# A change to a kernel

A Trainium2 kernel in raw Bass. Each change is traced through the code before it is run; then its result is given, and at the end why.

## The inputs

From the reference program:

~~~python
D_MODEL = 1024
BATCH = 1
SEQ = 512
DEPTH = 1
CHUNK = 64
EPS = 1e-6
ROPE_THETA = 10000.0
N_BRANCH = 3
D_BRANCH = 1024
MLSTM_HEADS = 4
MLSTM_HD = 256
D_MLSTM = MLSTM_HEADS * MLSTM_HD
CONV_W = 4
MLSTM_F_BIAS = 3.0
DSA_HEADS = 8
DSA_HD = 128
D_DSA = DSA_HEADS * DSA_HD
IDX_HEADS = 8
IDX_HD = 64
DSA_TOPK = 256
Q_BLOCK = 128
N_MEM = 256
MEM_HEADS = 4
MEM_HD = 256
D_MEM = MEM_HEADS * MEM_HD
SPLITS = (2 * D_MLSTM, D_MLSTM, 2 * MLSTM_HEADS, D_MLSTM, D_MLSTM,
          D_DSA, D_DSA, D_DSA, D_DSA, IDX_HEADS * IDX_HD, IDX_HD, IDX_HEADS,
          D_MEM, D_MEM, N_BRANCH * D_MODEL)
D_IN = (2 * D_MLSTM + D_MLSTM + 2 * MLSTM_HEADS + D_MLSTM + D_MLSTM
        + 4 * D_DSA + IDX_HEADS * IDX_HD + IDX_HD + IDX_HEADS
        + 2 * D_MEM + N_BRANCH * D_MODEL)
kernel_name = 'hybrid_mlstm_dsa_memxattn_block'
_drawn_inputs = setup_inputs
def setup_inputs(seed: int = 0) -> dict:
    key = jax.random.key(seed)
    ks = jax.random.split(key, 18)
    f32 = jnp.float32
    nrm = lambda k, shape, scale: jax.random.normal(k, shape, f32) * scale
    gain = lambda k, shape: 1.0 + 0.02 * jax.random.normal(k, shape, f32)
    x = jax.random.normal(ks[0], (BATCH, SEQ, D_MODEL), f32)
    mem = jax.random.normal(ks[1], (BATCH, N_MEM, D_MODEL), f32)
    offsets = jax.random.randint(ks[2], (BATCH, 1), 0, 1024, dtype=jnp.int32)
    positions = offsets + jnp.arange(SEQ, dtype=jnp.int32)[None, :]
    gate_off = jnp.array([0.0, MLSTM_F_BIAS], f32)[None, :, None]
    return {
        'x': x,
        'mem': mem,
        'positions': positions,
        'norm_g': gain(ks[3], (DEPTH, D_MODEL)),
        'mem_norm_g': gain(ks[4], (DEPTH, D_MODEL)),
        'w_in': nrm(ks[5], (DEPTH, D_MODEL, D_IN), D_MODEL ** -0.5),
        'conv_w': nrm(ks[6], (DEPTH, CONV_W, 2 * D_MLSTM), CONV_W ** -0.5),
        'conv_b': nrm(ks[7], (DEPTH, 2 * D_MLSTM), 0.01),
        'mlstm_gate_b': gate_off + nrm(ks[8], (DEPTH, 2, MLSTM_HEADS), 0.1),
        'mlstm_norm_g': gain(ks[9], (DEPTH, MLSTM_HEADS, MLSTM_HD)),
        'dsa_q_norm_g': gain(ks[10], (DEPTH, DSA_HD)),
        'dsa_k_norm_g': gain(ks[11], (DEPTH, DSA_HD)),
        'mem_q_norm_g': gain(ks[12], (DEPTH, MEM_HD)),
        'mem_k_norm_g': gain(ks[13], (DEPTH, MEM_HD)),
        'w_mem_kv': nrm(ks[14], (DEPTH, D_MODEL, 2 * D_MEM), D_MODEL ** -0.5),
        'w_branch': nrm(ks[15], (DEPTH, N_BRANCH, D_BRANCH, D_MODEL), D_BRANCH ** -0.5),
        'w_out': nrm(ks[16], (DEPTH, D_MODEL, D_MODEL), D_MODEL ** -0.5),
    }
def setup_inputs(seed=0):
    import zlib
    import numpy as np
    out = dict(_drawn_inputs(seed))
    spreads = {}
    factors = {'norm_g': 6.448,
     'mem_norm_g': 8.0,
     'conv_b': 8.0,
     'mlstm_norm_g': 8.0,
     'dsa_q_norm_g': 8.0,
     'dsa_k_norm_g': 8.0,
     'mem_q_norm_g': 8.0,
     'mem_k_norm_g': 8.0}
    for name, (base, spread) in spreads.items():
        noise = np.random.default_rng([zlib.crc32(name.encode()), seed]).standard_normal(out[name].shape)
        drawn = base * np.exp(spread * noise) if base else spread * noise
        out[name] = __import__('jax').numpy.asarray(drawn.astype(out[name].dtype))
    for name, factor in factors.items():
        out[name] = (out[name] * factor).astype(out[name].dtype)
    return out
~~~

## The kernel

This version passes the check below. Parts that the changes do not touch are left out, as marked.

~~~python
from contextlib import ExitStack
import numpy as np
import concourse.bass as bass
from concourse import mybir
F32 = mybir.dt.float32
F32R = mybir.dt.float32r
I32 = mybir.dt.int32
ALU = mybir.AluOpType
ACT = mybir.ActivationFunctionType
AX = mybir.AxisListType.X
P = 128
S = 512
D = 1024
TT = S // P
KT = D // P
KH = KT // 2
MEM = 256
MT = MEM // P
# ... lines 19 to 24 stand in the diff
M_HEADS, M_HD = 4, 256
TOPK = 128
EPS = 1e-6
# ... lines 28 to 66 left out
KV_PANEL, IDX_PANEL = (0, 1, 2, 4), 3
# ... lines 68 to 71 left out
MS = _plan.take(M_HEADS, 2 * M_HEADS, (M_HEADS,) * 4)
BS = _plan.take(2 * B_HEADS, 6 * B_HEADS, (2 * B_HEADS, 2 * B_HEADS, 2 * B_HEADS, B_HEADS))
AS = _plan.take(3 * A_HEADS, 5 * A_HEADS, (3 * A_HEADS,) * 4)
GB = _plan.take(4, 8, (4,) * 4)
GA = _plan.take(4, 8, (4,) * 4)
# ... lines 77 to 79 left out
        self.eng, self.sem, self.n, self.turn, self.base, self.per = eng, sem, 0, None, 0, 0
# ... lines 81 to 89 left out
        self.turn, self.per, self.base, self.entered = turn, per, self.n - first * per, self.n
# ... lines 91 to 94 left out
        self.turn = None
def hybrid_block(nc, x, mem, positions, norm_g, mem_norm_g, w_in, conv_w, conv_b, mlstm_gate_b,
# ... lines 97 to 99 left out
    with ctx:
        def sb(name, shape, dt=F32):
            return ctx.enter_context(nc.sbuf_tensor(name, shape, dt))
        def sem(name):
            return ctx.enter_context(nc.semaphore(name))
        hT_hi = sb("hT_hi", [P, KT, S], F32R)
        hT_lo = sb("hT_lo", [P, KT, S], F32R)
        w_raw = sb("w_raw", [P, 2, KH, S])
        w_hi = sb("w_hi", [P, 2, KH, S], F32R)
        w_lo = sb("w_lo", [P, 2, KH, S], F32R)
        y_hi = sb("y_hi", [P, KT, S], F32R)
        y_lo = sb("y_lo", [P, KT, S], F32R)
        yF = sb("yF", [P, KT * S])
        merged = sb("merged", [P, KT * S])
        ident = sb("ident", [P, P])
# ... lines 115 to 118 left out
        cols = sb("cols", [P, 92])
# ... lines 120 to 124 left out
        arena = sb("arena", [P, 9216])
        maxrow = sig[0:A_HEADS, 1, :]
        small = sb("small", [P, 192])
# ... lines 128 to 135 stand in the diff
        vec_rows = arena[0:92, 5 * D:5 * D + P]
        gain_rows = arena[:, 7 * D + P:7 * D + 3 * P]
        y_flat = [y[:, :, :].rearrange("p k n -> p (k n)") for y in (y_hi, y_lo)]
        memT_hi, memT_lo = [y[:, 0:KT * MEM].rearrange("p (k n) -> p k n", k=KT) for y in y_flat]
        idx2_hi, idx2_lo = [y[:, KT * MEM:KT * (MEM + I_COLS)].rearrange("p (k n) -> p k n", k=KT) for y in y_flat]
# ... lines 141 to 157 left out
        km_junk = arena[:, 5632:5888]
        kiF = arena[0:I_COLS, 8 * D + 512:9 * D]
        km_raw = merged[:, 2048:4096]
        rows = merged[0:A_HEADS, 0:2048].rearrange("p (r n) -> p r n", r=4)
        kmT = arena[:, 0:2048].rearrange("p (h n) -> p h n", h=M_HEADS)
        vm = arena[:, 2048:4096].rearrange("p (m n) -> p m n", m=MT)
# ... lines 164 to 187 left out
        xss, xrs = small[:, 8:14], small[:, 14:20]
        kss, krs = small[:, 20:28], small[:, 28:36]
# ... lines 190 to 201 left out
        a_den, a_ri, a_ss, a_s = (small2[:, 30 + 4 * j:34 + 4 * j] for j in range(4))
        scratch = small2[0:1, 48:52]
# ... lines 204 to 213 stand in the diff
        w_first_hi, w_first_lo = sem("w_first_hi"), sem("w_first_lo")
        idx2_hi_done, idx2_lo_done = sem("idx2_hi_done"), sem("idx2_lo_done")
        proj_done = [sem(f"proj_done{b}") for b in range(4)]
        bank_empty = [sem(f"bank_empty{b}") for b in range(4)]
        dve_step, act_step, pool_step = sem("dve_step"), sem("act_step"), sem("pool_step")
        consts = sem("consts")
        x_ssq, x_var, x_rstd, x_scaled = sem("x_ssq"), sem("x_var"), sem("x_rstd"), sem("x_scaled")
        x_turned, xT_hi, xT_lo = sem("x_turned"), sem("xT_hi"), sem("xT_lo")
# ... lines 222 to 231 left out
        km_squared, km_var, km_rstd, km_normed = (sem("km_squared"), sem("km_var"),
                                                             sem("km_rstd"), sem("km_normed"))
# ... lines 234 to 237 left out
        m_scaled, m_pturned, m_pcopied, m_vcopied, m_out, m_y = (sem("m_scaled"), sem("m_pturned"), sem("m_pcopied"),
# ... lines 239 to 250 left out
                                                sem("a_ozd"))
        g_merged, ones_set = sem("g_merged"), sem("ones_set")
# ... lines 253 to 258 stand in the diff
        wb = [w_branch[0, j] for j in range(3)]
        def turns_of(eng, steps, n, per, body):
# ... lines 261 to 269 left out
        def _(sp):
            def load(p, parts):
                for kh in range(2):
                    sp.wait_ge(w_lo_done, p * 2 + (kh - 1))
                    at = 0
                    for w, c0, n in parts:
                        sp.dma_start(w_raw[:, kh, :, at:at + n], w_cols(w, kh * KH, c0, n)).then_inc(w_landed[kh], 16)
                        at += n
            def load_half(p, w, c0, kh):
                sp.wait_ge(w_lo_done, p * 2 + kh - 1)
                sp.dma_start(w_raw[:, kh], w_cols(w, kh * KH, c0, 512)).then_inc(w_landed[kh], 16)
# ... lines 281 to 294 stand in the diff
                sp.dma_start(idx2_raw, w_idx2).then_inc(idx2_landed, 16)
                sp.dma_start(vec_rows[0:64, :], conv_w[0].rearrange("j (b n) -> (j b) n", n=P)).then_inc(vec_landed, 16)
                sp.dma_start(vec_rows[64:80, :], conv_b[0].rearrange("(b n) -> b n", n=P)).then_inc(vec_landed, 16)
                sp.dma_start(vec_rows[80:88, :], mlstm_norm_g[0].rearrange("h (b n) -> (h b) n", n=P)).then_inc(vec_landed, 16)
                sp.dma_start(vec_rows[88:90, :], mem_q_norm_g[0].rearrange("(b n) -> b n", n=P)).then_inc(vec_landed, 16)
                sp.dma_start(vec_rows[90:92, :], mem_k_norm_g[0].rearrange("(b n) -> b n", n=P)).then_inc(vec_landed, 16)
# ... lines 301 to 307 stand in the diff
                load(h + MS[0], [(wi, h * M_HD + C_QM, M_HD), (wi, h * M_HD + C_ZM, M_HD)])
            with sp.Fori(0, B_HEADS) as h:
                load(h * 2 + BS[0], [(wi, h * P + (C_QB + c * D), P) for c in range(3)])
                load(h * 2 + (BS[0] + 1), [(wi, h * P + C_ZB, P), (wi, h * P + (C_GATE + 2 * D), P), (wb[2], h * P, P)])
# ... lines 312 to 320 left out
            for t in range(TT):
                sp.dma_start(x_in[:, t], x[0, t * P:(t + 1) * P, :]).then_inc(x_again, 16)
            with sp.Fori(0, 2) as c:
                load(c + OUT[0], [(wo, c * 512, 512)])
            for c in range(2):
                for t in range(TT):
                    sp.wait_ge(bank_empty[t], OUT[2][t] + c + 1)
                    sp.dma_start(out[0, t * P:(t + 1) * P, c * 512:(c + 1) * 512],
                                 x_in[:, t, c * 512:(c + 1) * 512]).then_inc(out_sent, 16)
            sp.wait_ge(out_sent, 16 * 2 * TT)
        @block.tensor
        def _(pe):
# ... lines 333 to 343 stand in the diff
                return ins
            def panel(p, blocks, hooks=None):
                hooks = hooks or {}
                slot = 0
                for kh in range(2):
                    pe.wait_ge(w_lo_done, p * 2 + (kh + 1))
                    for n, (b, used, lhs, rhs, width, before) in enumerate(blocks):
# ... lines 351 to 361 left out
                        elif n == len(blocks) - 1:
                            ins.then_inc(w_used, 1)
# ... lines 364 to 367 left out
            def tokens(pair, t):
                return lambda kh: [lambda k, k0, w=w: w[:, k0 + k, t * P:(t + 1) * P] for w in pair]
            def all_tokens(pair):
                return lambda kh: [lambda k, k0, w=w: w[:, k0 + k, :] for w in pair]
            hT, yT = (hT_hi, hT_lo), (y_hi, y_lo)
# ... lines 373 to 387 stand in the diff
                pe.wait_ge(xT_lo, 9)
                turn(att[2][:, 0:92], vec_rows, ident[0:92, 0:92]).then_inc(vec_turned, 1)
            def ki_transposes():
                pe.wait_ge(bank_empty[NARROW_BANK], 2)
                pe.wait_ge(xT_lo, 10)
# ... lines 393 to 424 left out
            def logit(u):
# ... lines 426 to 434 left out
                mm(att[u % 3][:, 0:n], q, idxT[6][:, 0:n], start=True, stop=False)
                mm(att[u % 3][:, 0:n], q, idxT[7][:, 0:n], start=False, stop=True).then_inc(logits, 1)
# ... lines 437 to 446 stand in the diff
                        for hook in hooks.get(slot, ()):
                            hook()
                        b = 2 * (i % 2) + m
# ... lines 450 to 480 stand in the diff
                pe.wait_ge(xT_lo, 11 + kh)
                ins = products(banks[NARROW_BANK][0:I_COLS, :],
                               [lambda k, k0, w=w: w[:, k0 + k, :] for w in (idx2_hi, idx2_lo)],
                               all_tokens(hT)(kh), kh * KH, kh == 0, kh == 1)
# ... lines 485 to 632 left out
            def a_numerators(h):
                pe.wait_ge(a_atd, h * 4 + 4)
                if isinstance(h, int) and h == 0:
                    pe.wait_ge(ones_set, 1)
                pe.wait_ge(bank_empty[3], h * 3 + (AS[2][3] + 3))
                for t in range(TT):
                    for s in range(t + 1):
                        c = st_off(s) + (t - s) * P
                        ins = mm(att[t][:, 0:A_HD + 1], a_at[:, c:c + P], a_v[:, s, :], start=(s == 0), stop=(s == t))
                    ins.then_inc(a_num, 1)
            def a_turn_h(h):
                pe.wait_ge(a_hnd, h * 4 + 4)
                for e in range(2):
                    for t in range(TT):
                        ins = turn(att[e][:, t * P:(t + 1) * P], a_hn[:, t, e * P:(e + 1) * P], ident[:, :])
                    ins.then_inc(a_turned, 1)
# ... lines 649 to 662 left out
                                            for t in range(TT)])
            def a_spread_max_of(h):
# ... lines 665 to 680 stand in the diff
        @block.scalar
        def _(act):
            A_ = nc.scalar.activation
            steps = Steps(act, act_step)
            def split_hi(p, kh, loads, n, before=None):
                act.wait_ge(w_landed[kh], loads * 16)
                if kh == 1 and before is not None:
                    act.wait_ge(proj_done[before[0]], before[1])
                elif kh == 0 and not (isinstance(p, int) and p == 0):
                    act.wait_ge(w_used, p)
                A_(w_hi[:, kh, :, 0:n], w_raw[:, kh, :, 0:n], ACT.Copy).then_inc(w_hi_done, 1)
            def split_y(src, tiles=range(KT)):
# ... lines 693 to 774 stand in the diff
                    .then_inc(q_high, 1)
            def idx_copy(f):
                n = (2, 3, 4, 5, 6, 7, 0, 1)[f]
                act.wait_ge(idx_turned, n + 1)
                A_(idxT[f], att[(3, 0, 3, 3, 3, 3, 1, 2)[f]][:, :], ACT.Copy).then_inc(idx_copied, 1)
            act.wait_ge(proj_done[NARROW_BANK], 2)
            A_(kiF, banks[NARROW_BANK][0:I_COLS, :], ACT.Copy).then_inc(bank_empty[NARROW_BANK], 1)
# ... lines 782 to 791 left out
            def relus(lo, hi):
                for u in range(lo, hi):
# ... lines 794 to 797 left out
                    A_(relu[:, u % 2, 0:(t + 1) * P], att[u % 3][:, 0:(t + 1) * P], ACT.Relu,
                       scale=I_HD ** -0.5).then_inc(relued, 1)
# ... lines 800 to 833 left out
            def m_evac(h, first):
                for e in range(2):
                    act.wait_ge(proj_done[e], h + (MS[2][e] + 1))
                    if first and e == 0:
                        act.wait_ge(vec_copied, 2)
                        act.wait_ge(km_var, 1)
                    A_(m_qT[:, e, :], banks[e][:, :], ACT.Copy, scale=gqk[:, e:e + 1])
                    ins = A_(m_sq[:, e, :], banks[e][:, :], ACT.Square)
                    ins.then_inc(bank_empty[e], 1)
                for e in range(2):
                    b = 2 + e
                    act.wait_ge(proj_done[b], h + (MS[2][b] + 1))
                    if not first and e == 0:
                        act.wait_ge(m_y, h * 2)
                    A_(m_zs[:, e, :], banks[b][:, :], ACT.Silu).then_inc(bank_empty[b], 1)
            def m_body(h, first, last):
                p = h + MS[0]
                split_hi(p, 1, h * 2 + (MS[1] + 2), 512, (3, h + MS[2][3]))
                if first:
                    for g in range(M_HEADS):
                        act.wait_ge(km_turned, g + 1)
                        A_(kmT[:, g, :], att[g][:, :], ACT.Copy).then_inc(km_ready, 1)
# ... lines 856 to 869 stand in the diff
                    if t == 0:
                        act.wait_ge(b_bias, h + 1)
                    s_t = score[:, off(t):off(t + 1)]
                    A_(s_t, s_t, ACT.Exp, bias=nb[:, t:t + 1], scale=m_ps[:, t:t + 1],
                       accum_out=rsum[:, t:t + 1]).then_inc(b_exp, 1)
            def b_raw_copies(h, first):
                for t in range(TT):
                    act.wait_ge(proj_done[t], h * (2, 2, 2, 1)[t] + (BS[2][t] + 1))
                    if t == 0:
                        if first:
                            act.wait_ge(m_out, 2 * M_HEADS)
# ... lines 881 to 886 stand in the diff
                if first:
                    m_exps(M_HEADS - 1)
                else:
                    b_exps(h - 1)
                split_hi(p + 1, 0, h * 6 + (BS[1] + 6), 384)
# ... lines 892 to 900 stand in the diff
                    split_hi(p + 2, 0, h * 6 + (BS[1] + 9), 384)
                act.wait_ge(proj_done[0], h * 2 + (BS[2][0] + 2))
                if not first:
                    act.wait_ge(b_y, h)
                A_(b_zs, banks[0][:, :], ACT.Silu).then_inc(bank_empty[0], 1)
                act.wait_ge(proj_done[1], h * 2 + (BS[2][1] + 2))
                if not first:
                    act.wait_ge(bank_empty[2], h * 2 + BS[2][2])
                A_(sig[:, 0], banks[1][:, :], ACT.Sigmoid).then_inc(bank_empty[1], 1)
# ... lines 910 to 912 left out
            def a_norm(h):
                act.wait_ge(a_rinv, h + 1)
                for t in range(TT):
                    ins = A_(a_hn[:, t, :], att[t][:, 0:A_HD], ACT.Square, scale=a_ri[:, t:t + 1],
                             accum_out=a_ss[:, t:t + 1])
# ... lines 918 to 999 left out
        def _(dve):
# ... lines 1001 to 1003 left out
            def split_lo(p, kh, n):
                dve.wait_ge(w_hi_done, p * 2 + (kh + 1))
                V.tensor_tensor(w_lo[:, kh, :, 0:n], w_raw[:, kh, :, 0:n], w_hi[:, kh, :, 0:n].bitcast(F32),
                                ALU.subtract).then_inc(w_lo_done, 1)
            def split_y(src, times, tiles=range(KT)):
                for k in tiles:
                    dve.wait_ge(ys_hi, (times - 1) * KT + k + 1)
                    V.tensor_tensor(y_lo[:, k, :], src[:, k * S:(k + 1) * S], y_hi[:, k, :].bitcast(F32),
# ... lines 1012 to 1088 stand in the diff
            dve.wait_ge(vec_copied, 1)
            V.tensor_tensor(gqk[:, :], cols[:, 88:90], cols[:, 90:92], ALU.mult).then_inc(vec_copied, 1)
# ... lines 1091 to 1097 left out
            for part in (TWO_PI_HI, TWO_PI_MID, TWO_PI_LO):
                then(V.scalar_tensor_tensor(ang, turns, -part, ang, ALU.mult, ALU.add))
            then(V.tensor_scalar(turns, ang, float(np.pi / 2), float(-2 * np.pi), ALU.is_gt, ALU.mult))
            then(V.scalar_tensor_tensor(turns, ang, float(np.pi / 2), turns, ALU.add, ALU.add))
# ... lines 1102 to 1111 stand in the diff
                    V.tensor_copy(src32[:, :, half * 32:(half + 1) * 32],
                                  src.rearrange("p t (i two) -> p t i two", two=2)[:, :, :, 0]).then_inc(tabs32, 1)
            def rotate(a, b, src, cos, sin, heads):
                cb = cos.unsqueeze(1).to_broadcast([P, heads, I_HD])
# ... lines 1116 to 1167 left out
            def sums(lo, hi):
                for u in range(lo, hi):
# ... lines 1170 to 1175 left out
                    else:
                        V.scalar_tensor_tensor(acc, r, wi8[:, t, h:h + 1], acc, ALU.mult, ALU.add).then_inc(summed, 1)
# ... lines 1178 to 1180 left out
            rotate_keys()
            gate_in()
# ... lines 1183 to 1190 stand in the diff
            split_lo(KV_PANEL[3], 1, 512)
            q_lows(2)
            sums(4, 14)
            split_lo(MS[0], 0, 512)
# ... lines 1195 to 1198 left out
            def top_round(t):
                row = score[:, off(t):off(t + 1)]
                held()
                then(V.max(top8, row))
                held()
                then(V.match_replace(row, top8, row, TAKEN))
# ... lines 1205 to 1227 left out
            def m_rest(h):
                dve.wait_ge(bank_empty[3], h + (MS[2][3] + 1))
                for e in range(2):
                    dve.wait_ge(m_out, h * 2 + (e + 1))
                    V.tensor_tensor(yF[:, bass.ds(h * (2 * S) + e * S, S)], att[1 + e][:, :], m_zs[:, e, :],
                                    ALU.mult).then_inc(m_y, 1)
            def m_body(h, first, last):
                p = h + MS[0]
                split_lo(p, 1, 512)
                if first:
                    gate_scans()
                else:
# ... lines 1240 to 1246 stand in the diff
                    m_scale_p(h - 1)
                    m_probs(h - 1)
                split_lo(p + 1, 0, 384 if last else 512)
# ... lines 1250 to 1304 left out
            def b_body(h, first, last):
# ... lines 1306 to 1312 left out
                if first:
                    m_scale_p(M_HEADS - 1)
# ... lines 1315 to 1341 stand in the diff
                for b in range(4):
                    dve.wait_ge(proj_done[b], h * 3 + (AS[2][b] + 1))
# ... lines 1344 to 1454 left out
        def _(pool):
# ... lines 1456 to 1508 left out
def kernel(**inputs):
# ... lines 1510 to 1515 left out
    half = B_HD // 2
# ... lines 1517 to 1527 left out
~~~

## The check

Each version is built for the chip and then run in the instruction-level simulator with its race detector on. The run must end, and the outputs must be finite and agree with the reference within bounds. A version can fail by a data race, a semaphore race, a deadlock, NaN or inf, wrong values, a read of memory that it has not written, or a refusal by the build. The simulator fills memory that was never written with NaN and refuses most reads of bytes that still belong to an earlier tile.

## Change 1, to the kernel above

~~~diff
--- before.py
+++ after.py
@@ -19,6 +19,9 @@
 CONV = 4
 X_TILES = (1, 2, 3, 0)
 TURN_BANK = (0, 1, 0, 1, 2, 3, 0, 1, 2, 3, 0, 1)
+PIECES = ((0, 0, 1), (0, 1, 2), (0, 2, 3), (0, 3, 4), (1, 0, 2), (1, 2, 4), (0, 0, 2), (0, 2, 4))
+LAST_PIECES = {3: 16, 5: 16, 7: 32}
+WARM_TURNS = (8, 5)
 A_HEADS, A_HD = 4, 256
 B_HEADS, B_HD = 8, 128
 I_HEADS, I_HD = 8, 64
@@ -128,8 +131,8 @@
         x_in = yF[:, :].rearrange("p (t n) -> p t n", t=TT)
         mem_in = merged[:, 0:MT * D].rearrange("p (t n) -> p t n", t=MT)
         g_row = arena[:, 0:D]
-        memg_row = arena[0:1, D:2 * D]
-        ones_row = arena[0:1, 5 * D + 2 * P:5 * D + 3 * P]
+        memg_rows = arena[0:KT, D:D + P]
+        memg_col = cols[:, 0:KT]
         x_sc = arena[:, 2 * D:4 * D].rearrange("p (b n) -> p b n", b=2)
         junk = arena[:, 4 * D:5 * D]
         idx2_raw = arena[:, 8 * D - KT * I_COLS:8 * D].rearrange("p (k n) -> p k n", k=KT)
@@ -204,10 +207,11 @@
         banks = [ctx.enter_context(nc.psum_tensor(f"proj{b}", [P, S], F32)) for b in range(4)]
         att = [ctx.enter_context(nc.psum_tensor(f"att{b}", [P, S], F32)) for b in range(4)]
         x_landed = [sem(f"x_landed{t}") for t in range(TT)]
-        mem_landed = [sem(f"mem_landed{m}") for m in range(MT)]
-        g_landed, memg_landed, memg_spread = sem("g_landed"), sem("memg_landed"), sem("memg_spread")
-        first_landed = [sem(f"first_landed{k}") for k in range(KH - 1)]
-        ident_set, ones_row_set = sem("ident_set"), sem("ones_row_set")
+        mem_landed = [sem(f"mem_landed{n}") for n in range(2 * MT)]
+        g_landed, memg_landed, memg_turned = sem("g_landed"), sem("memg_landed"), sem("memg_turned")
+        memg_copied, mem_hi = sem("memg_copied"), sem("mem_hi")
+        piece_landed = [None if j in LAST_PIECES else sem(f"piece_landed{j}") for j in range(len(PIECES))]
+        ident_set = sem("ident_set")
         small_landed, vec_landed, ang_landed = sem("small_landed"), sem("vec_landed"), sem("ang_landed")
         w_landed, idx2_landed = [sem("w_landed0"), sem("w_landed1")], sem("idx2_landed")
         w_hi_done, w_lo_done, w_used = sem("w_hi_done"), sem("w_lo_done"), sem("w_used")
@@ -253,6 +257,10 @@
         ys_hi, ys_lo = sem("ys_hi"), sem("ys_lo")
         x_again, out_sent = sem("x_again"), sem("out_sent")
         block = ctx.enter_context(nc.Block())
+        def pieces_to(j):
+            return sum(1 for i in range(j + 1) if i not in LAST_PIECES)
+        def half_tile(n):
+            return (n % 2, n // 2) if n < 2 * MT else (n // 2, n % 2)
         def w_cols(w, k0, c0, n):
             return w[k0 * P:(k0 + KH) * P, bass.ds(c0, n)].rearrange("(k p) n -> p k n", p=P)
         wi, wkv, wo = w_in[0], w_mem_kv[0], w_out[0]
@@ -281,14 +289,33 @@
             def load_x(tiles):
                 for t in tiles:
                     sp.dma_start(x_in[:, t], x[0, t * P:(t + 1) * P, :]).then_inc(x_landed[t], 16)
-            for m in range(MT):
-                sp.dma_start(mem_in[:, m], mem[0, m * P:(m + 1) * P, :]).then_inc(mem_landed[m], 16)
-            sp.dma_start(w_raw[:, 1], w_cols(wkv, KH, 0, 512)).then_inc(w_landed[1], 16)
+            def load_mem(n):
+                m, half = half_tile(n)
+                at = slice(half * 512, (half + 1) * 512)
+                sp.dma_start(mem_in[:, m, at], mem[0, m * P:(m + 1) * P, at]).then_inc(mem_landed[n], 16)
+            def load_piece(j, c0):
+                kh, k0, k1 = PIECES[j]
+                sp.dma_start(w_raw[:, kh, k0:k1, :], wkv[(kh * KH + k0) * P:(kh * KH + k1) * P, c0:c0 + 512]
+                             .rearrange("(k p) n -> p k n", p=P))\
+                    .then_inc(w_landed[kh] if j in LAST_PIECES else piece_landed[j], 16)
+            load_mem(0)
+            for j in range(4):
+                load_piece(j, 0)
+            load_mem(1)
+            load_mem(2)
+            load_piece(4, 0)
+            load_piece(5, 0)
+            load_mem(3)
+            sp.wait_ge(w_lo_done, 1)
+            load_piece(6, 512)
+            load_piece(7, 512)
             sp.dma_start(g_row, norm_g.partition_broadcast(P)).then_inc(g_landed, 16)
-            load_x(X_TILES[:2])
-            load_half(KV_PANEL[1], wkv, 512, 0)
-            load_x(X_TILES[2:])
+            load_x(X_TILES[:1])
             load_half(KV_PANEL[1], wkv, 512, 1)
+            load_half(KV_PANEL[2], wkv, 2 * 512, 0)
+            load_x(X_TILES[1:3])
+            load_half(KV_PANEL[2], wkv, 2 * 512, 1)
+            load_x(X_TILES[3:])
             with nc.allow_non_contiguous_dma(reason="a few columns of vectors"):
                 sp.dma_start(pos_i, pos_cols).then_inc(ang_landed, 16)
                 sp.dma_start(invf, inv_freq.partition_broadcast(P)).then_inc(ang_landed, 16)
@@ -301,7 +328,6 @@
                 sp.dma_start(gain_rows[:, 0:P], dsa_q_norm_g.partition_broadcast(P)).then_inc(small_landed, 16)
                 sp.dma_start(gain_rows[:, P:2 * P], dsa_k_norm_g.partition_broadcast(P)).then_inc(small_landed, 16)
                 sp.dma_start(gate_b, mlstm_gate_b[0].rearrange("k h -> h k")).then_inc(small_landed, 16)
-            load(KV_PANEL[2], [(wkv, 2 * 512, 512)])
             load(IDX_PANEL, [(wi, C_QI, 512)])
             load(KV_PANEL[3], [(wkv, 3 * 512, 512)])
             with sp.Fori(0, M_HEADS) as h:
@@ -333,11 +359,11 @@
             mm, turn = nc.tensor.matmul, nc.tensor.transpose
             def products(ps, lhs, rhs, k0, first, last, before_k=None, mid=()):
                 for k in range(KH):
-                    if before_k is not None:
-                        pe.wait_ge(*before_k[k])
                     if k == KH // 2:
                         for hook in mid:
                             hook()
+                    if before_k is not None and before_k[k] is not None:
+                        pe.wait_ge(*before_k[k])
                     for j, (a, b) in enumerate(((0, 0), (0, 1), (1, 0))):
                         ins = mm(ps, lhs[a](k, k0), rhs[b](k, k0), start=(first and k == 0 and j == 0),
                                  stop=(last and k == KH - 1 and j == 2))
@@ -373,15 +399,19 @@
             def y_split(times):
                 return [(ys_lo, (times - 1) * KT + (kh + 1) * KH) for kh in range(2)]
             def turn_tile(n):
-                tile, half = n // 2, n % 2
-                pe.wait_ge(x_scaled, n + 1 if n < 2 * MT else MT + tile + 1)
+                tile, half = half_tile(n)
+                if n < 2 * MT:
+                    pe.wait_ge(mem_landed[n], 16)
+                else:
+                    pe.wait_ge(x_scaled, tile - MT + 1)
                 if n in (2, 3):
                     pe.wait_ge(xT_lo, n - 1)
                 if n >= 6:
                     pe.wait_ge(xT_lo, n - 3)
                 for k in range(4):
                     ins = turn(att[TURN_BANK[n]][:, k * P:(k + 1) * P],
-                               x_sc[:, tile % 2, (half * 4 + k) * P:(half * 4 + k + 1) * P], ident[:, :])
+                               (mem_in[:, tile] if n < 2 * MT else x_sc[:, tile % 2])
+                               [:, (half * 4 + k) * P:(half * 4 + k + 1) * P], ident[:, :])
                 ins.then_inc(x_turned, 1)
             def vector_transposes():
                 pe.wait_ge(vec_landed, 16 * 5)
@@ -437,10 +467,10 @@
             def some(call, lo, hi):
                 return [lambda u=u: call(u) for u in range(lo, hi)]
             memT = (memT_hi, memT_lo)
-            def kv_panel(i, hooks, first_k=None):
+            def kv_panel(i, hooks, by_piece=(None, None)):
                 p = KV_PANEL[i]
                 for kh in range(2):
-                    if first_k is None or kh == 1:
+                    if by_piece[kh] is None:
                         pe.wait_ge(w_lo_done, 2 * p + kh + 1)
                     for m in range(MT):
                         slot = 2 * kh + m
@@ -450,31 +480,28 @@
                         if kh == 0:
                             pe.wait_ge(bank_empty[b], KV_BANK_USES[i])
                         if i == 0:
-                            pe.wait_ge(xT_lo, 2 * m + kh + 1)
+                            pe.wait_ge(xT_lo, slot + 1)
                         ins = products(banks[b][:, :], tokens(memT, m)(kh), w_as_rhs(512)(kh), kh * KH, kh == 0, kh == 1,
-                                       first_k if slot == 0 else None, hooks.get(slot + 0.5, ()))
+                                       by_piece[kh] if m == 0 else None, hooks.get(slot + 0.5, ()))
                         if kh == 1:
                             ins.then_inc(proj_done[b], 1)
                         elif m == MT - 1:
                             ins.then_inc(w_used, 1)
-            def busy():
-                mm(att[0][:, :].rearrange("p (k n) -> p k n", k=4), ident[:, :],
-                   ident[:, :].unsqueeze(1).to_broadcast([P, 4, P]), start=True, stop=True)
+            def warm(n):
+                for _ in range(n):
+                    turn(att[3][:, 0:P], ident[:, :], ident[:, :])
             pe.wait_ge(ident_set, 1)
-            busy()
-            pe.wait_ge(ones_row_set, 1)
+            warm(WARM_TURNS[0])
             pe.wait_ge(memg_landed, 16)
-            for half in range(2):
-                mm(att[2 + half][:, :], ones_row, memg_row[:, half * 512:(half + 1) * 512], start=True, stop=True)\
-                    .then_inc(memg_spread, 1)
-            busy()
-            busy()
+            turn(att[2][:, 0:KT], memg_rows, ident[0:KT, 0:KT]).then_inc(memg_turned, 1)
             turn_tile(0)
-            turn_tile(1)
-            kv_panel(0, {1: some(turn_tile, 2, 4), 3: some(turn_tile, 4, 6)},
-                     [(w_first_lo, 1), (w_first_lo, 2), (w_first_lo, 3), (w_lo_done, 1)])
-            kv_panel(1, {1: some(turn_tile, 6, 8), 3: some(turn_tile, 8, 10)})
-            kv_panel(2, {1: some(turn_tile, 10, 12), 2: [vector_transposes]})
+            warm(WARM_TURNS[1])
+            kv_panel(0, {0.5: some(turn_tile, 1, 2), 1: some(turn_tile, 2, 3), 2: some(turn_tile, 3, 4)},
+                     ([(w_first_lo, 1), (w_first_lo, 2), (w_first_lo, 3), (w_lo_done, 1)],
+                      [(w_first_lo, 4), None, (w_lo_done, 2), None]))
+            kv_panel(1, {2: some(turn_tile, 4, 6)}, ([(w_first_lo, 5), None, (w_lo_done, 3), None], None))
+            kv_panel(2, {1: some(turn_tile, 6, 8), 2: some(turn_tile, 8, 10), 3: some(turn_tile, 10, 12),
+                         3.5: [vector_transposes]})
             pe.wait_ge(idx2_lo_done, 1)
             pe.wait_ge(bank_empty[NARROW_BANK], 1)
             for kh in range(2):
@@ -665,16 +692,16 @@
                 pe.wait_ge(a_params, h + 1)
                 a_spread_max(h)
             turns_of(pe, None, A_HEADS, 0, a_body)
-            def gated(sec, j, n, before, hooks=None):
+            def gated(sec, j, order, before, hooks=None):
                 panel(j + sec[0], [(b, j + sec[2][b], w_as_lhs(b * P), all_tokens(hT if b < 2 else yT), S,
-                                    before if b == 2 else None) for b in (2, 3, 0, 1)], hooks)
+                                    before if b == 2 else None) for b in order], hooks)
             g = A_HEADS - 1
-            gated(GB, 0, 0, y_split(2), {1: [lambda: a_numerators(g)], 5: [lambda: a_turn_h(g)]})
+            gated(GB, 0, (2, 3, 0, 1), y_split(2), {1: [lambda: a_numerators(g)], 5: [lambda: a_turn_h(g)]})
             with pe.Fori(1, 4) as j:
-                gated(GB, j, 0, None)
-            gated(GA, 0, 0, y_split(3))
+                gated(GB, j, (2, 3, 0, 1), None)
+            gated(GA, 0, (0, 1, 2, 3), y_split(3))
             with pe.Fori(1, 4) as j:
-                gated(GA, j, 0, None)
+                gated(GA, j, (2, 3, 0, 1), None)
             for c in range(2):
                 panel(OUT[0] + c, [(t, OUT[2][t] + c, tokens(yT, t), w_as_rhs(512), 512,
                                     y_split(4) if c == 0 and t == 0 else None) for t in range(TT)])
@@ -693,82 +720,108 @@
                 for k in tiles:
                     A_(y_hi[:, k, :], src[:, k * S:(k + 1) * S], ACT.Copy).then_inc(ys_hi, 1)
             def square(i):
-                act.wait_ge(mem_landed[i] if i < MT else x_landed[X_TILES[i - MT]], 16)
+                if i < MT:
+                    act.wait_ge(mem_landed[i], 16)
+                    act.wait_ge(mem_landed[MT + i], 16)
+                else:
+                    act.wait_ge(x_landed[X_TILES[i - MT]], 16)
                 if i:
                     act.wait_ge(x_ssq, i)
                 src = mem_in[:, i] if i < MT else x_in[:, X_TILES[i - MT]]
                 A_(junk, src, ACT.Square, accum_out=xss[:, i:i + 1]).then_inc(x_ssq, 1)
-            def turned_at(n):
-                i, half = n // 2, n % 2
-                c = i if i < MT else X_TILES[i - MT]
-                return (slice(None), slice(half * 4, half * 4 + 4), slice(c * P, (c + 1) * P))
+            def mem_high(n):
+                i, half = half_tile(n)
+                if n == 0:
+                    act.wait_ge(memg_copied, 1)
+                act.wait_ge(x_turned, n + 1)
+                for k in range(4):
+                    kk = half * 4 + k
+                    ins = A_(memT_hi[:, kk, i * P:(i + 1) * P], att[TURN_BANK[n]][:, k * P:(k + 1) * P], ACT.Copy,
+                             scale=memg_col[:, kk:kk + 1])
+                ins.then_inc(mem_hi, 1)
             def high(n):
                 act.wait_ge(x_turned, n + 1)
-                A_((memT_hi if n < 2 * MT else hT_hi)[turned_at(n)],
+                i, half = half_tile(n)
+                c = X_TILES[i - MT]
+                A_(hT_hi[:, half * 4:half * 4 + 4, c * P:(c + 1) * P],
                    att[TURN_BANK[n]][:, :].rearrange("p (k n) -> p k n", k=4), ACT.Copy).then_inc(xT_hi, 1)
-            def first_high(k):
-                act.wait_ge(first_landed[k] if k < KH - 1 else w_landed[0], 16)
-                A_(w_hi[:, 0, k, :], w_raw[:, 0, k, :], ACT.Copy).then_inc(w_first_hi if k < KH - 1 else w_hi_done, 1)
+            def piece_high(j):
+                kh, k0, k1 = PIECES[j]
+                if j in LAST_PIECES:
+                    act.wait_ge(w_landed[kh], LAST_PIECES[j])
+                else:
+                    act.wait_ge(piece_landed[j], 16)
+                if j == 6:
+                    act.wait_ge(w_used, 1)
+                A_(w_hi[:, kh, k0:k1, :], w_raw[:, kh, k0:k1, :], ACT.Copy)\
+                    .then_inc(w_hi_done if j in LAST_PIECES else w_first_hi, 1)
+            def km_square(n):
+                m, h = n // M_HEADS, n % M_HEADS
+                act.wait_ge(bank_empty[2 * (h // 2) + m], 1)
+                if n:
+                    act.wait_ge(km_squared, n)
+                A_(km_junk, km_raw[:, m * D + h * M_HD:m * D + (h + 1) * M_HD], ACT.Square, accum_out=kss[:, n:n + 1])\
+                    .then_inc(km_squared, 1)
             def kv_evac(i, m):
                 b = 2 * (i % 2) + m
                 act.wait_ge(proj_done[b], KV_BANK_USES[i] + 1)
+                if i == 0:
+                    act.wait_ge(x_rstd, m + 1)
                 if i < 2:
-                    for e in range(2):
-                        g = m * M_HEADS + 2 * i + e
-                        A_(km_junk, banks[b][:, e * M_HD:(e + 1) * M_HD], ACT.Square, accum_out=kss[:, g:g + 1])\
-                            .then_inc(km_squared, 1)
-                        act.wait_ge(km_squared, i * 4 + m * 2 + e + 1)
-                    A_(km_raw[:, m * D + i * 512:m * D + (i + 1) * 512], banks[b][:, :], ACT.Copy)\
+                    A_(km_raw[:, m * D + i * 512:m * D + (i + 1) * 512], banks[b][:, :], ACT.Copy, scale=xrs[:, m:m + 1])\
                         .then_inc(bank_empty[b], 1)
                 else:
                     if i == 2 and m == 0:
                         act.wait_ge(x_turned, 12)
-                    A_(vm[:, m, (i - 2) * 512:(i - 1) * 512], banks[b][:, :], ACT.Copy)\
+                    A_(vm[:, m, (i - 2) * 512:(i - 1) * 512], banks[b][:, :], ACT.Copy, scale=xrs[:, m:m + 1])\
                         .then_inc(bank_empty[b], 1)
-            act.dma_start(memg_row, mem_norm_g[0:1, :]).then_inc(memg_landed, 16)
-            for k in range(KH):
-                act.dma_start(w_raw[:, 0, k, :], wkv[k * P:(k + 1) * P, 0:512])\
-                    .then_inc(first_landed[k] if k < KH - 1 else w_landed[0], 16)
+            act.dma_start(memg_rows, mem_norm_g[0].rearrange("(k n) -> k n", n=P)).then_inc(memg_landed, 16)
+            piece_high(0)
+            mem_high(0)
+            piece_high(1)
+            piece_high(2)
+            piece_high(3)
+            mem_high(1)
+            mem_high(2)
+            piece_high(4)
+            piece_high(5)
+            mem_high(3)
+            piece_high(6)
+            piece_high(7)
             square(0)
             square(1)
-            first_high(0)
-            first_high(1)
-            high(0)
-            first_high(2)
-            high(1)
-            first_high(3)
-            split_hi(0, 1, 1, 512)
-            high(2)
-            high(3)
             square(2)
-            square(3)
-            split_hi(1, 0, 2, 512)
             kv_evac(0, 0)
+            kv_evac(0, 1)
+            split_hi(1, 1, 2, 512, (1, 1))
             high(4)
             high(5)
-            split_hi(1, 1, 2, 512, (1, 1))
+            split_hi(2, 0, 3, 512)
+            square(3)
             square(4)
-            square(5)
-            kv_evac(0, 1)
+            kv_evac(1, 0)
+            kv_evac(1, 1)
+            split_hi(2, 1, 3, 512, (3, 1))
             high(6)
             high(7)
-            split_hi(2, 0, 3, 512)
-            kv_evac(1, 0)
+            square(5)
             high(8)
             high(9)
-            split_hi(2, 1, 3, 512, (3, 1))
             act.wait_ge(idx2_landed, 16)
             A_(idx2_hi, idx2_raw, ACT.Copy).then_inc(idx2_hi_done, 1)
-            kv_evac(1, 1)
             high(10)
             high(11)
             split_hi(IDX_PANEL, 0, 4, 512)
             kv_evac(2, 0)
+            for n in range(4):
+                km_square(n)
             split_hi(IDX_PANEL, 1, 4, 512, (1, 2))
             kv_evac(2, 1)
             act.wait_ge(ang_ready, 1)
             A_(sind.rearrange("p t n -> p (t n)"), ang, ACT.Sin).then_inc(sincos, 1)
             A_(cosd.rearrange("p t n -> p (t n)"), turns, ACT.Sin).then_inc(sincos, 1)
+            for n in range(4, 8):
+                km_square(n)
             def q_highs(t):
                 act.wait_ge(qi_rotated, t + 1)
                 A_(q_pair[t][:, :, 0].bitcast(F32R), qi_rot[:, t].rearrange("p (h n) -> p h n", h=I_HEADS), ACT.Copy)\
@@ -856,14 +909,14 @@
                 else:
                     m_exps(h - 1)
                 if last:
-                    split_hi(p + 1, 0, BS[1] + 3, 384)
-                else:
-                    split_hi(p + 1, 0, h * 2 + (MS[1] + 4), 512)
-                m_evac(h, first)
-                if first:
                     act.wait_ge(gate_cols, 1)
                     A_(gcols[:, 1].rearrange("p h t -> p (h t)"), gcols[:, 1].rearrange("p h t -> p (h t)"), ACT.Exp,
                        scale=-1.0).then_inc(em_done, 1)
+                if last:
+                    split_hi(p + 1, 0, BS[1] + 3, 384)
+                else:
+                    split_hi(p + 1, 0, h * 2 + (MS[1] + 4), 512)
+                m_evac(h, first)
             turns_of(act, steps, M_HEADS, 0, m_body)
             def b_exps(h):
                 for t in range(TT):
@@ -881,6 +934,12 @@
                         else:
                             act.wait_ge(b_out, h)
                     A_(b_raw[:, t, :], banks[t][:, 0:384], ACT.Copy).then_inc(bank_empty[t], 1)
+                    if first and t == 1:
+                        act.wait_ge(m_y, 2 * M_HEADS)
+                        act.wait_ge(xT_lo, 2 * (TT + MT))
+                        split_y(yF, range(0, 2))
+                    if first and t == 2:
+                        split_y(yF, range(2, 5))
             def b_body(h, first, last):
                 p = h * 2 + BS[0]
                 split_hi(p, 1, h * 6 + (BS[1] + 3), 384, (3, BS[2][3]) if first else (2, h * 2 + BS[2][2]))
@@ -892,9 +951,7 @@
                 b_raw_copies(h, first)
                 split_hi(p + 1, 1, h * 6 + (BS[1] + 6), 384, (3, h + (BS[2][3] + 1)))
                 if first:
-                    act.wait_ge(m_y, 2 * M_HEADS)
-                    act.wait_ge(xT_lo, 2 * (TT + MT))
-                    split_y(yF)
+                    split_y(yF, range(5, KT))
                 if last:
                     split_hi(p + 2, 0, AS[1] + 2, 512)
                 else:
@@ -1012,77 +1069,79 @@
                                     ALU.subtract).then_inc(ys_lo, 1)
             V.memset(ones[:, :], 1.0)
             V.memset(minus_half[:, :], -0.5).then_inc(consts, 1)
-            V.memset(ones_row, 1.0).then_inc(ones_row_set, 1)
             def variance(i):
                 dve.wait_ge(x_ssq, i + 1)
                 V.tensor_scalar(xss[:, i:i + 1], xss[:, i:i + 1], 1.0 / D, EPS, ALU.mult, ALU.add).then_inc(x_var, 1)
-            def mem_scale(i, half):
-                if half == 0:
-                    dve.wait_ge(x_rstd, i + 1)
-                dve.wait_ge(memg_spread, half + 1)
-                at = slice(half * 512, (half + 1) * 512)
-                V.scalar_tensor_tensor(x_sc[:, i, at], mem_in[:, i, at], xrs[:, i:i + 1], att[2 + half][:, :],
-                                       ALU.mult, ALU.mult).then_inc(x_scaled, 1)
             def x_scale(i):
                 dve.wait_ge(x_rstd, i + 1)
                 if i == MT:
                     dve.wait_ge(g_landed, 16)
-                dve.wait_ge(x_turned, 2 * (i - 1))
+                if i >= MT + 2:
+                    dve.wait_ge(x_turned, 2 * (i - 1))
                 V.scalar_tensor_tensor(x_sc[:, i % 2, :], x_in[:, X_TILES[i - MT]], xrs[:, i:i + 1], g_row,
                                        ALU.mult, ALU.mult).then_inc(x_scaled, 1)
+            def mem_low(n):
+                i, half = half_tile(n)
+                dve.wait_ge(mem_hi, n + 1)
+                for k in range(4):
+                    kk = half * 4 + k
+                    ins = V.scalar_tensor_tensor(memT_lo[:, kk, i * P:(i + 1) * P], att[TURN_BANK[n]][:, k * P:(k + 1) * P],
+                                                 memg_col[:, kk:kk + 1],
+                                                 memT_hi[:, kk, i * P:(i + 1) * P].bitcast(F32), ALU.mult, ALU.subtract)
+                ins.then_inc(xT_lo, 1)
             def low(n):
-                dve.wait_ge(xT_hi, n + 1)
-                i, half = n // 2, n % 2
-                hi, lo, c = (memT_hi, memT_lo, i) if i < MT else (hT_hi, hT_lo, X_TILES[i - MT])
+                dve.wait_ge(xT_hi, n + 1 - 2 * MT)
+                i, half = half_tile(n)
+                c = X_TILES[i - MT]
                 at = (slice(None), slice(half * 4, half * 4 + 4), slice(c * P, (c + 1) * P))
-                V.tensor_tensor(lo[at], att[TURN_BANK[n]][:, :].rearrange("p (k n) -> p k n", k=4),
-                                hi[at].bitcast(F32), ALU.subtract).then_inc(xT_lo, 1)
-            def first_low(k):
-                if k < KH - 1:
-                    dve.wait_ge(w_first_hi, k + 1)
-                else:
-                    dve.wait_ge(w_hi_done, 1)
-                V.tensor_tensor(w_lo[:, 0, k, :], w_raw[:, 0, k, :], w_hi[:, 0, k, :].bitcast(F32), ALU.subtract)\
-                    .then_inc(w_first_lo if k < KH - 1 else w_lo_done, 1)
+                V.tensor_tensor(hT_lo[at], att[TURN_BANK[n]][:, :].rearrange("p (k n) -> p k n", k=4),
+                                hT_hi[at].bitcast(F32), ALU.subtract).then_inc(xT_lo, 1)
+            def piece_low(j):
+                kh, k0, k1 = PIECES[j]
+                if j in LAST_PIECES:
+                    dve.wait_ge(w_hi_done, 1 + sorted(LAST_PIECES).index(j))
+                else:
+                    dve.wait_ge(w_first_hi, pieces_to(j))
+                V.tensor_tensor(w_lo[:, kh, k0:k1, :], w_raw[:, kh, k0:k1, :], w_hi[:, kh, k0:k1, :].bitcast(F32),
+                                ALU.subtract).then_inc(w_lo_done if j in LAST_PIECES else w_first_lo, 1)
+            dve.wait_ge(memg_turned, 1)
+            V.tensor_copy(memg_col, att[2][:, 0:KT]).then_inc(memg_copied, 1)
+            dve.wait_ge(memg_copied, 1)
+            piece_low(0)
+            mem_low(0)
+            piece_low(1)
+            piece_low(2)
+            piece_low(3)
+            mem_low(1)
+            mem_low(2)
+            piece_low(4)
+            piece_low(5)
+            mem_low(3)
+            piece_low(6)
+            piece_low(7)
             variance(0)
-            mem_scale(0, 0)
             variance(1)
-            mem_scale(0, 1)
-            first_low(0)
-            low(0)
-            first_low(1)
-            mem_scale(1, 0)
-            first_low(2)
-            first_low(3)
-            mem_scale(1, 1)
-            low(1)
-            low(2)
-            split_lo(0, 1, 512)
-            low(3)
             variance(2)
-            variance(3)
             x_scale(2)
-            split_lo(1, 0, 512)
-            x_scale(3)
+            split_lo(1, 1, 512)
             low(4)
             low(5)
-            split_lo(1, 1, 512)
+            split_lo(2, 0, 512)
+            variance(3)
             variance(4)
+            x_scale(3)
+            x_scale(4)
+            split_lo(2, 1, 512)
+            low(6)
+            low(7)
             variance(5)
-            low(6)
-            x_scale(4)
-            low(7)
-            split_lo(2, 0, 512)
             x_scale(5)
             low(8)
             low(9)
-            split_lo(2, 1, 512)
             dve.wait_ge(idx2_hi_done, 1)
             V.tensor_tensor(idx2_lo, idx2_raw, idx2_hi.bitcast(F32), ALU.subtract).then_inc(idx2_lo_done, 1)
             low(10)
             low(11)
-            dve.wait_ge(km_squared, 8)
-            V.tensor_scalar(kss, kss, 1.0 / M_HD, EPS, ALU.mult, ALU.add).then_inc(km_var, 1)
             split_lo(IDX_PANEL, 0, 512)
             dve.wait_ge(vec_turned, 1)
             V.tensor_copy(cols[:, :], att[2][:, 0:92]).then_inc(vec_copied, 1)
@@ -1102,10 +1161,14 @@
             V.tensor_scalar(ang, ang, PI_IN, -PI_IN, ALU.min, ALU.max)
             V.tensor_scalar(turns, turns, PI_IN, -PI_IN, ALU.min, ALU.max).then_inc(ang_ready, 1)
             split_lo(IDX_PANEL, 1, 512)
-            dve.wait_ge(km_rstd, 1)
-            km3 = km_raw.rearrange("p (g n) -> p g n", n=M_HD)
-            V.tensor_tensor(km3, km3, krs.unsqueeze(2).to_broadcast([P, MT * M_HEADS, M_HD]),
-                            ALU.mult).then_inc(km_normed, 1)
+            def km_variance():
+                dve.wait_ge(km_squared, 8)
+                V.tensor_scalar(kss, kss, 1.0 / M_HD, EPS, ALU.mult, ALU.add).then_inc(km_var, 1)
+            def km_norm():
+                dve.wait_ge(km_rstd, 1)
+                km3 = km_raw.rearrange("p (g n) -> p g n", n=M_HD)
+                V.tensor_tensor(km3, km3, krs.unsqueeze(2).to_broadcast([P, MT * M_HEADS, M_HD]),
+                                ALU.mult).then_inc(km_normed, 1)
             dve.wait_ge(sincos, 2)
             for src, src32 in ((cosd, cos32), (sind, sin32)):
                 for half in range(2):
@@ -1183,8 +1246,10 @@
             k_lows()
             rotate_queries(1)
             q_lows(0)
+            km_variance()
             rotate_queries(2)
             q_lows(1)
+            km_norm()
             split_lo(KV_PANEL[3], 0, 512)
             sums(0, 4)
             rotate_queries(3)
@@ -1240,7 +1305,7 @@
                     m_norms(h - 1)
                 tile = 1 if first else 2 if last else 3
                 rounds = 16 if first else 10 if last else 8
-                early = 8 if first else 2
+                early = 6 if first else 2
                 for r in range(early):
                     top_round(tile)
                 if not first:
@@ -1315,27 +1380,30 @@
                     m_probs(M_HEADS - 1)
                 split_lo(p + 1, 0, 384)
                 if first:
+                    for r in range(3):
+                        top_round(2)
                     m_rest(M_HEADS - 1)
-                    for r in range(4):
-                        top_round(2)
+                    top_round(2)
+                    split_y(yF, 1, range(0, 4))
                 else:
                     b_probs(h - 1)
                 split_lo(p + 1, 1, 384)
                 if first:
-                    split_y(yF, 1)
+                    split_y(yF, 1, range(4, KT))
                 else:
                     b_finish(h - 1)
                 b_rotary(h)
                 split_lo(p + 2, 0, 512 if last else 384)
                 dve.wait_ge(b_turned, h * 2 + 2)
                 V.tensor_copy(b_kT, att[1][:, :]).then_inc(b_kcopied, 1)
+                if first:
+                    top_round(2)
                 dve.wait_ge(bank_empty[1], h * 2 + (BS[2][1] + 2))
                 dve.wait_ge(proj_done[2], h * 2 + (BS[2][2] + 2))
                 V.tensor_tensor(merged[:, bass.ds(h * S, S)], banks[2][:, :], sig[:, 0], ALU.mult)\
                     .then_inc(bank_empty[2], 1)
                 if first:
-                    for r in range(2):
-                        top_round(2)
+                    top_round(2)
                     make_masks()
             turns_of(dve, steps, B_HEADS, B_PER, b_body)
             def a_conv_all(h):
~~~

### Trace

1. Hunks in order.
 - Constants `PIECES`, `LAST_PIECES`, `WARM_TURNS`. `memg_rows` (arena rows 0:8) and `memg_col` (`cols[:,0:8]`) replace `memg_row` and `ones_row`.
 - Semaphores: `mem_landed` x4, `memg_turned`, `memg_copied`, `mem_hi`, `piece_landed`. Helpers `pieces_to`, `half_tile`.
 - SP: first loads become pieces, x loads are respread, and panel 2 loads earlier.
 - PE: `products` hook order, `turn_tile` from raw `mem_in`, `kv_panel(by_piece)`, `warm` into att[3], new hook slots, `gated` bank order.
 - ACT: `mem_high`, `piece_high`, `km_square`, a scaled `kv_evac`, new order. In `m_body`, the `gcols` Exp moves. `split_y` is split into 0:2, 2:5, 5:8.
 - DVE: `mem_low`, `piece_low`, new order, `km_variance` and `km_norm` later, `early` 8 to 6, tile-2 rounds spread, `split_y` in two parts.

2. Do the piece counts agree? Pieces 3, 5 and 7 raise `w_landed[0]` to 16, `w_landed[1]` to 16 and `w_landed[0]` to 32. `load_half(1,..,1)` gives `w_landed[1]` 32, and the panel 2 halves give 48 and 48. The waits are 16, 16, 32, then `split_hi(1,1,2)` 32 and `split_hi(2,*,3)` 48. `pieces_to` gives 1, 2, 3, 4, 5 for j = 0, 1, 2, 4, 6, and PE waits on `w_first_lo` 1..3, 4, 5. `w_lo_done` is 1, 2, 3 for pieces 3, 5, 7, then 4, 5, 6. All agree.

3. Can a load overwrite `w_raw` still in use? Pieces 6 and 7 sit behind `sp.wait_ge(w_lo_done, 1)`, which follows piece_low(3). `load_half(1,1)` waits 2, `load_half(2,0)` waits 3 and `load_half(2,1)` waits 4. Each is the last reader of that half. For `w_hi[0]`, `if j == 6: act.wait_ge(w_used, 1)` covers PE's panel 0 reads. Closed.

4. Mem transposes: `half_tile` gives n=0..3 as (0,0),(1,0),(0,1),(1,1). `kv_panel(0)` waits `xT_lo >= slot + 1`: slot 1 (kh 0, m 1) needs n=1, slot 2 needs n=2, slot 3 needs n=3. Hooks issue turn 1 mid slot 0, turn 2 at slot 1, turn 3 at slot 2, each before its need. Banks 0 and 1 are reused behind `xT_lo >= n-1`: n=2 waits 1, n=3 waits 2. For n=6, `xT_lo >= 3` covers bank 0; n=8 waits 5 for bank 2; n=10 waits 7. `square(i)` waits `mem_landed[i]` and `[2+i]`, both halves of tile i.

5. Is `memg_col` written before it is read and kept? The DMA lands in `memg_rows`, PE turns it into att[2][:,0:8], DVE copies it to cols, and ACT and DVE wait `memg_copied`. The later `V.tensor_copy(cols, ...)` follows DVE's wait `mem_hi >= 4`, so ACT has finished reading. The warm turns write att[3] before turn 5 in PE program order. `mem_low` has one PSUM input and an SBUF pointer scalar, which is legal. The missing rstd returns as `scale=xrs[:, m:m+1]`; output partitions are tokens, so it is the right axis.

6. x tiles: `x_scaled` counts only x tiles, and `turn_tile(4)` waits 1. `x_scale(4)` waits `x_turned` 6 and `x_scale(5)` waits 8, covering the two `x_sc` buffers. `xT_hi` 1 matches `low(4)`. In panel 1, PE waits `w_lo_done` 4, from `split_lo(1,1)`, which follows `x_scale(2)`. Its rstd needs `square(2)`, issued before `kv_evac(0,0)`. No cycle. In panel 2, turns 6..11 have their scales ahead of them on DVE, and `vector_transposes` needs `xT_lo` 9, from low(8).

7. Key norm: `km_square(n)` waits ACT's own `bank_empty` for bank 2*(h//2)+m, the writer of that part of `km_raw`. DVE waits `km_squared` 8, then km_rstd. The Pool program and some of the other arena views beside `km_junk` are left out, so no fault is shown there.

8. First B turn: ACT copies banks 0 and 1, then waits `m_y` 8. DVE's `m_rest(3)` needs `m_out` 8, already awaited by ACT at t == 0, and `bank_empty[3]` from `m_evac(3)`. DVE's `split_y(0:4)` needs `ys_hi` 4, available after ACT's t == 2 copy, which needs only panel p. Tiles 5:8 follow `split_hi(p+1, 1)`. Tile 2 gets 3+1+1+1 = 6 rounds, as 4+2 before. This closes.

9. The moved Exp in ACT `m_body`. Before, the two lines `act.wait_ge(gate_cols, 1)` and `A_(gcols[:, 1]..., ACT.Exp, scale=-1.0).then_inc(em_done, 1)` stood under `if first:` after `m_evac`. The removed lines include that `if first:`. The context line now directly above them is `if last:`. A second `if last:` then holds `split_hi`. So on turn 0 nothing raises `em_done`, on turns 1 and 2 nothing does, and on turn 3 it becomes 1.

10. Who needs it? `gcols[:, 1]` is taken over all heads and tokens, exp(-m), the floor of the mLSTM denominator. DVE calls `m_norms(h - 1)` in each turn after the first, so head 0's denominator is due in turn 1, followed by `m_scale_p(h - 1)` and `m_probs(h - 1)`. The body of `m_norms` is left out, but a floor used for head 0 needs the Exp first, and the earlier version must have ordered that cross-engine read; `em_done` is the semaphore raised for it.

11. Following turn 1: DVE reaches head 0's denominator with `em_done` 0 and stands. No scaled output follows, so head 0's `m_out` and `m_rest(0)` do not come and `m_y` stays below 2. ACT in turn 1 finishes `m_exps(0)`, then in `m_evac(1)` meets `if not first and e == 0: act.wait_ge(m_y, h * 2)`, that is `m_y >= 2`. ACT cannot get to turn 3, where the Exp stands. DVE waits on ACT and ACT on DVE. Were the wait outside the rolled body, the read would be unordered instead, which is less likely in code that passed the race detector.

12. `gated(GA, 0, (0, 1, 2, 3))` still puts `before` on b == 2 and keeps every bank once. It is harmless.

13. Weighing: the piece, transpose and key-norm restructuring closes on the printed lines. The Exp now in the last head's turn is met on every schedule and starves head 0's normalisation, so the forecast is a hang in the mLSTM section. The remaining doubt is the unseen body of `m_norms`.

Verdict before the run: it deadlocks (chance of passing: 13 in 100).

### Result

The version failed with a data race.

~~~text
RaceCondition: Single-core race (core 0)
WRITE(w_hi) without proper synchronization with prior op READ(w_hi) which is PE instruction #4217, but this WRITE is only synchronized with PE instructions through #4215.
Prior Instruction I-3512 :  PE Matmult out=[dt.float32@proj2_set:[[512, 128], [1, 512]]] in=[dt.float32r@y_lo_set+2048:[[4096, 128], [1, 512]], dt.float32r@w_hi_set+2304:[[4096, 128], [1, 128]]] start_tensor_calc=False stop_tensor_calc=False tile_size=(128, 128) tile_position=(0, 0) 
Current Instruction I-4681 : ACT Activation wait:S[proj_done1]>=R[Activation_tmp_4678] out=[dt.float32r@w_hi_set+2048:[[4096, 128], [1, 2048]]] in=[dt.float32@w_raw_set+2048:[[4096, 128], [1, 2048]], 0, 1, 0] func=ActivationFunctionType.Copy  update:S[w_hi_done]++1
~~~

## Trying a fix

The ACT write covers `w_hi[:, 1]` (offset 2048) and waits only on `proj_done1`. The unfinished PE read, #4217, feeds `proj2` from offset 2304 = 2048 + 2 * 128: half 1, k 0, bank 2, the `y_lo` product. In `split_hi`, kh 1 takes one bank's `proj_done` as proof that the whole previous panel is read; for gate panels that is likely bank 1, by a left-out call. Change 1's `gated(GA, 0, (0, 1, 2, 3), y_split(3))` puts banks 2 and 3 after it, so step 12 wrongly called the order harmless. Bank 1 must finish last. Order (0, 2, 3, 1) supplies that while keeping an `hT` block ahead of the y wait. The other printed `gated` calls and the memory panels end on the awaited bank.

~~~diff
--- before.py
+++ after.py
@@ -700,5 +700,5 @@
             with pe.Fori(1, 4) as j:
                 gated(GB, j, (2, 3, 0, 1), None)
-            gated(GA, 0, (0, 1, 2, 3), y_split(3))
+            gated(GA, 0, (0, 2, 3, 1), y_split(3))
             with pe.Fori(1, 4) as j:
                 gated(GA, j, (2, 3, 0, 1), None)
~~~

With bank 1 last, its second-half `proj_done` increment follows every read of `w_hi[:, 1]` in that panel, so the same ACT wait suffices. Counts and buffers are unchanged; bank 0 still precedes the y wait, and no bank needs evacuation within the panel, so a new deadlock is unlikely. The remaining doubt is what the race hid: the later output panels, and values if the Exp moved under `if last:` leaves earlier heads with an unconverted floor. Chance of passing: 82 in 100.

The patched version passed the check.

The run confirms that the race is gone and that outputs agree within the bounds; the patched version was not run on a chip. It cures the fault without added waits, and gives up one of the two `hT` blocks that change 1 put ahead of the y wait. The message prints the wait on `proj_done1` for ACT's write of half 1, so the bank is shown; only the call that passes it is left out. The moved Exp is in the patched version too, and its pass shows no fault from it under the check.

## Why change 1 failed

A wait on one bank releases a shared weight half only if no product that reads that half comes after that bank's last one, since PE matmuls complete in program order, by the Trainium skill's tensor engine page. Before the change, `(2, 3, 0, 1)` gave that order. On a chip the engines run independently, so banks 2 and 3 may multiply with the next panel's weights. That harm was not run.

The trace in hindsight. Step 12 went wrong: "keeps every bank once. It is harmless." It checked membership and `before`, and assumed that position did not matter. `split_hi` was printed with its single-bank guard, and the hunks left ACT's gate section, a left-out part, as it was. Step 3 examined the `w_used` side of `w_hi` reuse only and never asked what `proj_done` promises for half 1.

Step 9 read the hunk rightly, with the Exp under `if last:`; steps 10 and 11 then supplied the body of `m_norms` by guess and built a hang on it. The failing run reached the gate panels, and the patched version keeps the same Exp placement and passes, so the forecast hang did not occur. Placing the first need of `em_done` in turn 1 had no printed support. Step 13 rested the forecast on that, though it named the unseen body of `m_norms` as its remaining doubt.

To carry over. When the order of output blocks in a matmul panel changes, find every wait that takes one bank's completion as the release of the shared weight buffer, and check that no product that reads that buffer comes after this bank's last one, or that the wait now names the bank that is last.
